# A change to a kernel

A Trainium2 kernel in Tile for eight cores. Each change is traced through the code before it is run; then its result is given, and at the end why.

## The inputs

From the reference program:

~~~python
D_MODEL = 2048
BATCH = 1
SEQ = 256
DEPTH = 2
N_META = 16
N_MIXERS = 2
N_SC_LAYERS = (DEPTH + 1) // 2
N_GDN_LAYERS = DEPTH // 2
SC_WIDTH = 3
GDN_NK = 16
GDN_NV = 32
GDN_DK = 128
GDN_DV = 128
GDN_QK_DIM = GDN_NK * GDN_DK
GDN_V_DIM = GDN_NV * GDN_DV
GDN_CONV_DIM = 2 * GDN_QK_DIM + GDN_V_DIM
GDN_PROJ_DIM = GDN_CONV_DIM + GDN_V_DIM + 2 * GDN_NV
GDN_CONV_WIDTH = 4
CHUNK = 64
D_FF = ((math.ceil(8 * D_MODEL / 3) + 255) // 256) * 256
NORM_EPS = 1e-6
L2_EPS = 1e-6
kernel_name = "hybrid_shortconv_gdn_meta"
_drawn_inputs = setup_float32
def setup_float32(seed: int = 0) -> dict:
    key = jax.random.key(0)
    ks = jax.random.split(key, 20)
    f32 = jnp.float32
    def nrm(k, shape, fan_in):
        return jax.random.normal(k, shape, f32) * (fan_in ** -0.5)
    def gain(k, shape):
        return 1.0 + 0.02 * jax.random.normal(k, shape, f32)
    return {
        "x": jax.random.normal(ks[0], (BATCH, SEQ, D_MODEL), f32),
        "meta_tokens": jax.random.normal(ks[1], (N_META, D_MODEL), f32),
        "mixer_norm": gain(ks[2], (DEPTH, D_MODEL)),
        "ffn_norm": gain(ks[3], (DEPTH, D_MODEL)),
        "sc_w_in": nrm(ks[4], (N_SC_LAYERS, D_MODEL, 3 * D_MODEL), D_MODEL),
        "sc_conv_w": nrm(ks[5], (N_SC_LAYERS, SC_WIDTH, D_MODEL), SC_WIDTH),
        "sc_w_out": nrm(ks[6], (N_SC_LAYERS, D_MODEL, D_MODEL), D_MODEL),
        "gdn_w_in": nrm(ks[7], (N_GDN_LAYERS, D_MODEL, GDN_PROJ_DIM), D_MODEL),
        "gdn_conv_w": nrm(ks[8], (N_GDN_LAYERS, GDN_CONV_WIDTH, GDN_CONV_DIM), GDN_CONV_WIDTH),
        "gdn_a_log": jnp.log(jax.random.uniform(ks[9], (N_GDN_LAYERS, GDN_NV), f32, 1.0, 16.0)),
        "gdn_dt_bias": 1.0 + 0.1 * jax.random.normal(ks[10], (N_GDN_LAYERS, GDN_NV), f32),
        "gdn_norm_w": gain(ks[11], (N_GDN_LAYERS, GDN_DV)),
        "gdn_w_out": nrm(ks[12], (N_GDN_LAYERS, GDN_V_DIM, D_MODEL), GDN_V_DIM),
        "ffn_w_gate": nrm(ks[13], (DEPTH, D_MODEL, D_FF), D_MODEL),
        "ffn_w_up": nrm(ks[14], (DEPTH, D_MODEL, D_FF), D_MODEL),
        "ffn_w_down": nrm(ks[15], (DEPTH, D_FF, D_MODEL), D_FF),
        "final_norm": gain(ks[16], (D_MODEL,)),
    }
def setup_float32(seed=0):
    import zlib
    import numpy as np
    out = dict(_drawn_inputs(seed))
    spreads = {}
    factors = {'ffn_norm': 3.412,
     'gdn_dt_bias': 64.0,
     'gdn_norm_w': 40.046,
     'final_norm': 8.417,
     'gdn_a_log': 8.0}
    for name, (base, spread) in spreads.items():
        noise = np.random.default_rng([zlib.crc32(name.encode()), seed]).standard_normal(out[name].shape)
        drawn = base * np.exp(spread * noise) if base else spread * noise
        out[name] = __import__('jax').numpy.asarray(drawn.astype(out[name].dtype))
    for name, factor in factors.items():
        out[name] = (out[name] * factor).astype(out[name].dtype)
    return out
def setup_inputs():
    return {k: jnp.asarray(v).astype(jnp.bfloat16) for k, v in setup_float32(0).items()}
~~~

## The kernel

This version passes the check below.

~~~python
import numpy as np
import concourse.bass as bass
from concourse import mybir
BF = mybir.dt.bfloat16
F32 = mybir.dt.float32
AF = mybir.ActivationFunctionType
ALU = mybir.AluOpType
ET = mybir.EngineType
G8 = [list(range(8))]
ALL = ("core_a", "core_b", "hbm")
NT = 272
EPS = 1e-6
RING = 9
CH = [(0, 16), (16, 128), (144, 128)]
def input_shard_spec():
    return {
        "x": (None, None, ALL),
        "meta_tokens": (None, ALL),
        "mixer_norm": (None, ALL),
        "ffn_norm": (None, ALL),
        "sc_conv_w": (None, None, ALL),
        "sc_w_out": (None, None, ALL),
        "gdn_a_log": (None, ALL),
        "gdn_dt_bias": (None, ALL),
        "gdn_w_out": (None, None, ALL),
        "ffn_w_gate": (None, None, ALL),
        "ffn_w_up": (None, None, ALL),
        "ffn_w_down": (None, None, ALL),
        "final_norm": (ALL,),
    }
def _consts():
    import ml_dtypes
    s = np.arange(128)[:, None]
    c = np.arange(128)[None, :]
    blocks = [-1.0 * (s == c), (s <= c), (s > c)]
    for l in range(7):
        b = 1 << l
        blocks.append((s // (2 * b) == c // (2 * b)) & (s // b % 2 == 0) & (c // b % 2 == 1))
    cb = np.concatenate([np.asarray(m, np.float32) for m in blocks], axis=1)
    return cb.astype(ml_dtypes.bfloat16), (s == c).astype(ml_dtypes.bfloat16)
def kernel(tc, ins, outs):
    nc = tc.nc
    from contextlib import ExitStack
    es = ExitStack()
    with es:
        _body(tc, nc, ins, outs, es)
def _body(tc, nc, ins, outs, es):
    wp = es.enter_context(tc.sbuf_pool(name="wp", bufs=1))
    xp = es.enter_context(tc.sbuf_pool(name="xp", bufs=1))
    cp = es.enter_context(tc.sbuf_pool(name="cp", bufs=1))
    lp = es.enter_context(tc.sbuf_pool(name="lp", bufs=1))
    pp = es.enter_context(tc.psum_pool(name="pp", bufs=1))
    def acc(name):
        return pp.tile([128, 512], F32, name=name, tag="acc", bufs=4)
    def msc(name, dt=F32):
        return pp.tile([128, 512 if dt == F32 else 1024], dt, name=name, tag="ms", bufs=4)
    mm = nc.tensor.matmul
    seq = {"prev": [], "cur": [], "cls": None}
    def nosync(d, p):
        tc.add_manual_dep(d.ins, p.ins.name, mybir.DependencyInfo(mybir.DependencyClass.NoSync, mybir.DependencyReason.DATA), reason="order")
    def act(cls, out, in_, fn, **kw):
        if cls != seq["cls"]:
            seq["prev"], seq["cur"], seq["cls"] = seq["cur"] or seq["prev"], [], cls
        d = nc.scalar.activation(out, in_, fn, **kw)
        for p in seq["prev"]:
            nosync(d, p)
        seq["cur"].append(d)
        return d
    def slab(tag, name):
        return xp.tile([128, 2176], BF, name=name, tag=tag)
    x, meta = ins["x"], ins["meta_tokens"]
    hraw12 = cp.tile([128, 2, 256], BF, name="hraw12")
    hraw0 = cp.tile([16, 256], BF, name="hraw0")
    hraw = [hraw0, hraw12[:, 0], hraw12[:, 1]]
    nc.sync.dma_start(out=hraw12[:], in_=x[0].rearrange("(n p) c -> p n c", p=128))
    dl = nc.scalar.dma_start
    cb_np, id_np = _consts()
    cbt = nc.inline_tensor(cb_np, name="cmask")
    idt = nc.inline_tensor(id_np, name="cident")
    idb_t = cp.tile([128, 128], BF, name="idb_t")
    rows = [lp.tile([16, 128], BF, name="rows_a"), lp.tile([48, 128], BF, name="rows_b")]
    for t in rows:
        nc.vector.memset(t[:], 0.0)
    R_MN, R_FN, R_SCC, R_GC, R_GN = 0, 4, 8, 14, 46
    dl(out=rows[0][0:4, :], in_=ins["mixer_norm"][:, :].rearrange("l (j p) -> (l j) p", p=128))
    nc.sync.dma_start(out=idb_t[:], in_=idt[:, :])
    dl(out=rows[0][4:8, :], in_=ins["ffn_norm"][:, :].rearrange("l (j p) -> (l j) p", p=128))
    nc.sync.dma_start(out=hraw0[:], in_=meta[:, :])
    dl(out=rows[0][8:14, :], in_=ins["sc_conv_w"][0].rearrange("t (j p) -> (t j) p", p=128))
    pid_s = nc.sync.partition_id()
    pid_v = nc.vector.partition_id()
    cb = cp.tile([128, 10, 128], BF, name="cb")
    ident, nident, tle, mgt = idb_t[:], cb[:, 0], cb[:, 1], cb[:, 2]
    alog = cp.tile([128, 4], BF, name="alog")
    dtb = cp.tile([128, 4], BF, name="dtb")
    fnb = cp.tile([128, 256], BF, name="fnb")
    def late_loads():
        dl = nc.sync.dma_start
        gcw = ins["gdn_conv_w"]
        for r0, k, o in ((0, 2, pid_s * 256), (8, 2, pid_s * 256 + 2048), (16, 4, pid_s * 512 + 4096)):
            for t in range(4):
                dl(out=rows[1][r0 + k * t:r0 + k * t + k, :], in_=gcw[0, t, bass.ds(o, 128 * k)].rearrange("(j p) -> j p", p=128))
        dl(out=rows[1][32:33, :], in_=ins["gdn_norm_w"][:, :])
        dl(out=cb[:], in_=cbt[:, :].rearrange("p (m c) -> p m c", m=10))
        dl(out=alog[:], in_=ins["gdn_a_log"][:, :].broadcast_to([128, 4]))
        dl(out=dtb[:], in_=ins["gdn_dt_bias"][:, :].broadcast_to([128, 4]))
        dl(out=fnb[:], in_=ins["final_norm"][:].rearrange("(o f) -> o f", o=1).broadcast_to([128, 256]))
    eps_t = cp.tile([128, 1], F32, name="eps_t")
    nc.vector.memset(eps_t[:], EPS)
    qeps_t = cp.tile([128, 1], F32, name="qeps_t")
    nc.vector.memset(qeps_t[:], 128.0 * EPS * EPS)
    ones_b = cp.tile([128, 128], BF, name="ones_b")
    nc.vector.memset(ones_b[:], 1.0)
    ones_f = cp.tile([8, 128], F32, name="ones_f")
    nc.vector.memset(ones_f[:], 1.0)
    wrm = cp.tile([128, 1], F32, name="wrm")
    nc.vector.memset(wrm[:], 1.0)
    wrm2 = cp.tile([128, 1], F32, name="wrm2")
    ea = cp.tile([128, 4], F32, name="ea")
    def preload(cls, fn):
        act(cls, wrm2[:], wrm[:], fn)
    preload("rs", AF.Abs_reciprocal_sqrt)
    specs = []
    def add(cols, fn, tag="w4", k=8):
        specs.append((cols, fn, tag, k))
        return len(specs) - 1
    def half(w, col, n, i):
        return lambda t: nc.sync.dma_start(out=t, in_=w[:, bass.ds(col, n)].rearrange("(r i p) c -> p i r c", i=2, p=128)[:, i])
    def half_s(w, c0, n, i):
        return lambda t: nc.sync.dma_start(out=t, in_=w[:, c0:c0 + n].rearrange("(r i p) c -> p i r c", i=2, p=128)[:, i])
    w_in = ins["sc_w_in"][0]
    S_IN = {}
    for wi in range(3):
        for i in range(2):
            S_IN[wi, i] = add(256, half(w_in, pid_s * 256 + wi * 2048, 256, i))
    S_OUT = [add(256, half_s(ins["sc_w_out"][0], 0, 256, i)) for i in range(2)]
    def add_ffn(l):
        wg, wu, wd = ins["ffn_w_gate"][l], ins["ffn_w_up"][l], ins["ffn_w_down"][l]
        gu4 = {}
        for i in range(2):
            gu4["g", i] = add(256, half_s(wg, 0, 256, i))
            gu4["u", i] = add(256, half_s(wu, 0, 256, i))
        def w7(i, q):
            def f(t):
                def src(w, a, b):
                    return w[:, a:b].rearrange("(r i p) c -> p i r c", i=2, p=128)[:, i, 4 * q:4 * q + 4]
                nc.sync.dma_start(out=t[:, :, 0:448], in_=src(wg, 256, 704))
                nc.sync.dma_start(out=t[:, :, 448:512], in_=src(wu, 640, 704))
                return nc.sync.dma_start(out=t[:, :, 512:896], in_=src(wu, 256, 640))
            return f
        gu7 = {}
        for i in range(2):
            for q in range(2):
                gu7[i, q] = add(896, w7(i, q), "w7", 4)
        def dn(j):
            n = 128 if j < 5 else 64
            return lambda t: nc.sync.dma_start(out=t[0:n], in_=wd.rearrange("(r q) c -> q r c", q=704)[128 * j:128 * j + n])
        dwn = [add(256, dn(j)) for j in range(6)]
        return gu4, gu7, dwn
    F0 = add_ffn(0)
    w_g = ins["gdn_w_in"][0]
    S_BA = add(64, lambda t: nc.sync.dma_start(out=t, in_=w_g[:, 12288:12352].rearrange("(t p) c -> p t c", p=128)), "wba", 16)
    S_K = [add(256, half(w_g, pid_s * 256 + 2048, 256, i)) for i in range(2)]
    S_Q = [add(256, half(w_g, pid_s * 256, 256, i)) for i in range(2)]
    S_V = [[add(256, half(w_g, pid_s * 512 + 4096 + 256 * h, 256, i)) for i in range(2)] for h in range(2)]
    S_Z = [[add(256, half(w_g, pid_s * 512 + 8192 + 256 * h, 256, i)) for i in range(2)] for h in range(2)]
    w_go = ins["gdn_w_out"][0]
    def gout(c):
        return lambda t: nc.sync.dma_start(out=t, in_=w_go[1024 * c:1024 * (c + 1), :].rearrange("(k p) c -> p k c", p=128))
    S_GO = [add(256, gout(c)) for c in range(4)]
    F1 = add_ffn(1)
    bufs = {"w4": RING, "w7": 4, "wba": 1}
    live = {"w4": 0, "w7": 0, "wba": 0}
    wt = {}
    state = {"next": 0}
    hist = []
    def pump(upto=None, limit=10 ** 6):
        while state["next"] < min(limit, len(specs)):
            j = state["next"]
            cols, fn, tag, k = specs[j]
            if live[tag] >= bufs[tag]:
                assert upto is None or j > upto, (j, upto, tag)
                break
            t = wp.tile([128, k, cols], BF, name=f"w{j}", tag=tag, bufs=bufs[tag])
            d = fn(t[:])
            if len(hist) >= 3:
                tc.add_manual_dep(d.ins, hist[-3].ins.name, mybir.DependencyInfo(mybir.DependencyClass.Sync, mybir.DependencyReason.DATA), reason="throttle")
            hist.append(d)
            wt[j] = t
            live[tag] += 1
            state["next"] += 1
    def W(j):
        if j not in wt:
            pump(j)
        return wt[j]
    def free(*js):
        for j in js:
            live[specs[j][2]] -= 1
        pump()
    pump(limit=6)
    late_loads()
    pump()
    hres = cp.tile([128, 2, NT], F32, name="hres")
    vec = cp.tile([128, 64], F32, name="vec")
    cdg = cp.tile([128, 38, 128], BF, name="cdg")
    def vectors(t, a, n, k, after=None):
        pv = msc("pv", BF)
        d = nc.tensor.transpose(pv[:, 0:n], t[:], ident[0:n, 0:n])
        if after is not None:
            nosync(d, after)
        nc.vector.tensor_copy(vec[:, a:a + k], pv[:, 0:k])
    def diags(a, b):
        nc.gpsimd.tensor_tensor(cdg[:, a:b], ident.unsqueeze(1).broadcast_to([128, b - a, 128]),
                                vec[:, R_SCC + a:R_SCC + b].unsqueeze(2).broadcast_to([128, b - a, 128]), ALU.mult)
    vectors(rows[0], 0, 16, 14)
    diags(0, 6)
    def rstd_of(ps_ap, n, scale, name):
        r = lp.tile([128, n], F32, name=name, tag="rstd", bufs=2)
        act("rs", r[:], ps_ap, AF.Abs_reciprocal_sqrt, bias=eps_t[:, 0:1], scale=scale)
        return r
    def xg(name, shape, dt=BF):
        return xp.tile(shape, dt, name=name)
    cc1_out = {"x0": slab("e0", "g_x0")[:].rearrange("p (r c) -> p r c", r=8), "x1": slab("e1", "g_x1")[:].rearrange("p (r c) -> p r c", r=8)}
    for nm in ["y0", "y1", "h10", "h11", "a0", "a1", "a2", "a3", "a4", "a5"]:
        cc1_out[nm] = slab("g_" + nm, "g_" + nm)[:].rearrange("p (r c) -> p r c", r=8)
    for nm in ["s0", "s1", "s2"]:
        cc1_out[nm] = xp.tile([8, NT], F32, name="g_" + nm, tag="g_" + nm)[:]
    cc1_names = list(cc1_out) + ["h20", "h21"]
    cc1_shared = list(cc1_out.values())
    cc1_out["h20"], cc1_out["h21"] = cc1_out["y0"], cc1_out["y1"]
    def send(cc, d, nm, src, m=128):
        dst = d[nm]
        k = list(d).index(nm)
        if len(dst.shape) == 2:
            inc = cc.remote_dma_broadcast_einops(dst[:], src, remote_sem=cc.sems[k], repeat="R p f -> S (R p) f")
        elif len(dst.shape) == 4:
            inc = cc.remote_dma_broadcast_einops(dst[:], src, remote_sem=cc.sems[k], repeat="R p a f -> S p R a f")
        else:
            inc = cc.remote_dma_broadcast_einops(dst[0:m], src, remote_sem=cc.sems[k], repeat="R p f -> S p R f")
        cc.wait_inc(cc.sems[k], inc, acquire=[dst[:] if len(dst.shape) == 2 else dst[0:m]])
    def h_out(cc, d, ps, i, n, wcol, names, stat_ps, o=0, first=False):
        hs = hres[:, i, o:o + n]
        if first:
            nc.vector.tensor_copy(hs, ps)
        else:
            nc.vector.tensor_tensor(hs, ps, hs, ALU.add)
        hw = lp.tile([128, n], BF, name="hw", tag="hw", bufs=4)
        nc.scalar.activation(hw[:], hs, AF.Copy, scale=vec[:, wcol + i:wcol + i + 1])
        if names[i] is not None:
            send(cc, d, names[i], hw[:])
        sq = lp.tile([128, n], BF, name="sq", tag="sq", bufs=2)
        nc.scalar.activation(sq[:], hs, AF.Square)
        mm(stat_ps[0:1, 0:n], lhsT=ones_b[:, 0:1], rhs=sq[:], start=(i == 0), stop=(i == 1))
        return hw
    def stat_out(cc, d, nm, stat_ps, n):
        st = lp.tile([1, n], F32, name="st", tag="st", bufs=2)
        nc.vector.tensor_copy(st[:], stat_ps[0:1, 0:n])
        send(cc, d, nm, st[:])
    def stat_in(d, nm, n, name):
        ps = msc("pstat")
        mm(ps[:, 0:n], lhsT=ones_f[:], rhs=d[nm][:], start=True, stop=True)
        return rstd_of(ps[:, 0:n], n, 1.0 / 2048, name)
    def glu(g_ps, u_ps, rs, n, pa, shift=0):
        m = pa
        gs = lp.tile([128, n], BF, name="gs", tag="gs", bufs=2)
        nc.vector.tensor_tensor(gs[0:m], g_ps, rs[0:m], ALU.mult)
        us = lp.tile([128, n], BF, name="us", tag="us", bufs=2)
        nc.vector.tensor_tensor(us[0:m], u_ps, rs[0:m], ALU.mult)
        sl = lp.tile([128, n], BF, name="sl", tag="sl", bufs=2)
        act("silu", sl[0:m], gs[0:m], AF.Silu)
        ac = lp.tile([128, n], BF, name="ac", tag="ac", bufs=3)
        nc.vector.tensor_tensor(ac[0:m], sl[0:m], us[0:m], ALU.mult)
        return ac
    def gu_w(F, j):
        gu4, gu7, _ = F
        if j < 2:
            return (lambda i, r: W(gu4["g", i])[:, r, 128 * j:128 * j + 128],
                    lambda i, r: W(gu4["u", i])[:, r, 128 * j:128 * j + 128])
        if j < 5:
            a = 128 * (j - 2)
            return (lambda i, r: W(gu7[i, r // 4])[:, r % 4, a:a + 128],
                    lambda i, r: W(gu7[i, r // 4])[:, r % 4, 512 + a:512 + a + 128])
        return (lambda i, r: W(gu7[i, r // 4])[:, r % 4, 384:512],)
    def ffn_gu(F, cc, d, hn, rs, n, names, last=True):
        gu4, gu7, _ = F
        for j in range(6):
            ws = gu_w(F, j)
            pss = [acc("gu") for _ in ws]
            for w, ps in zip(ws, pss):
                for i in range(2):
                    for r in range(8):
                        mm(ps[:, 0:n], lhsT=w(i, r), rhs=hn[i][:, r, 0:n], start=(i == 0 and r == 0), stop=(i == 1 and r == 7))
            if j < 5:
                ac = glu(pss[0][:, 0:n], pss[1][:, 0:n], rs, n, 128)
                send(cc, d, names[j], ac[:])
            else:
                ac = glu(pss[0][0:64, 0:n], pss[0][64:128, 0:n], rs, n, 64)
                send(cc, d, names[j], ac[0:64], 64)
            if last and j == 1:
                free(*gu4.values())
        if last:
            free(*gu7.values())
    with tc.collective(replica_groups=G8, shared_outs=cc1_shared, sems=len(cc1_out)) as cc:
        stp = msc("stp")
        for i in range(2):
            pt = pp.tile([128, 1024], BF, name="pt", tag="acc", bufs=4)
            for n in range(3):
                o, m = CH[n]
                nc.tensor.transpose(pt[:, o:o + m], hraw[n][0:m, i * 128:(i + 1) * 128], ident[0:m, 0:m])
            h_out(cc, cc1_out, pt[:, 0:NT], i, NT, R_MN, ["x0", "x1"], stp, first=True)
        stat_out(cc, cc1_out, "s0", stp, NT)
        rs0 = stat_in(cc1_out, "s0", NT, "rs0")
        rsq = lp.tile([128, NT], F32, name="rsq", tag="cv", bufs=2)
        nc.vector.tensor_tensor(rsq[:], rs0[:], rs0[:], ALU.mult)
        xT = [cc1_out["x0"], cc1_out["x1"]]
        for i in range(2):
            pss = []
            for wi in (1, 2, 0):
                ps = acc(f"sc{wi}")
                for ii in range(2):
                    for r in range(8):
                        lastmm = mm(ps[:, 0:NT], lhsT=W(S_IN[wi, ii])[:, r, 128 * i:128 * i + 128], rhs=xT[ii][:, r, :],
                           start=(ii == 0 and r == 0), stop=(ii == 1 and r == 7))
                pss.append(ps)
            pc, pu, pb = pss
            cs = lp.tile([128, NT], BF, name="cs", tag="gs", bufs=2)
            nc.vector.tensor_tensor(cs[:], pc[:, 0:NT], rsq[:], ALU.mult)
            cu = lp.tile([128, NT + 2], BF, name="cu", tag="cu", bufs=2)
            nc.vector.memset(cu[:, 0:2], 0.0)
            nc.vector.tensor_tensor(cu[:, 2:], pu[:, 0:NT], cs[:], ALU.mult)
            cv = msc("cv")
            for t in range(3):
                mm(cv[:, 0:NT], lhsT=cdg[:, 2 * t + i], rhs=cu[:, t:NT + t], start=(t == 0), stop=(t == 2))
            bs = lp.tile([128, NT], BF, name="bs", tag="bs", bufs=2)
            nc.vector.tensor_tensor(bs[:], pb[:, 0:NT], rs0[:], ALU.mult)
            y = lp.tile([128, NT], BF, name="y", tag="ac", bufs=3)
            nc.vector.tensor_tensor(y[:], cv[:, 0:NT], bs[:], ALU.mult)
            send(cc, cc1_out, f"y{i}", y[:])
        free(*S_IN.values())
        vectors(rows[1], 14, 48, 48, after=lastmm)
        diags(6, 22)
        diags(22, 38)
        yg = [cc1_out["y0"], cc1_out["y1"]]
        pm = [acc("so0"), acc("so1")]
        for ii in range(2):
            for m in range(2):
                for r in range(8):
                    d = mm(pm[m][:, 0:NT], lhsT=W(S_OUT[ii])[:, r, 128 * m:128 * m + 128], rhs=yg[ii][:, r, :],
                           start=(ii == 0 and r == 0), stop=(ii == 1 and r == 7))
                    if ii == 0 and r == 0:
                        nosync(d, lastmm)
        free(*S_OUT)
        stp = msc("stp")
        for m in range(2):
            h_out(cc, cc1_out, pm[m][:, 0:NT], m, NT, R_FN, ["h10", "h11"], stp)
        stat_out(cc, cc1_out, "s1", stp, NT)
        hn = [cc1_out["h10"], cc1_out["h11"]]
        rs1 = stat_in(cc1_out, "s1", NT, "rs1")
        ffn_gu(F0, cc, cc1_out, hn, rs1, NT, [f"a{j}" for j in range(6)])
        preload("rs", AF.Abs_reciprocal_sqrt)
        pm = [acc("dn0"), acc("dn1")]
        for m in range(2):
            for j in range(6):
                k = 128 if j < 5 else 64
                for r in range(8):
                    mm(pm[m][:, 0:NT], lhsT=W(F0[2][j])[0:k, r, 128 * m:128 * m + 128], rhs=cc1_out[f"a{j}"][0:k, r, :],
                       start=(j == 0 and r == 0), stop=(j == 5 and r == 7))
            if m == 1:
                free(*F0[2])
        stp = msc("stp")
        for m in range(2):
            h_out(cc, cc1_out, pm[m][:, 0:NT], m, NT, R_MN + 2, ["h20", "h21"], stp)
        stat_out(cc, cc1_out, "s2", stp, NT)
    hn = [cc1_out["h20"], cc1_out["h21"]]
    live["w7"] += 4
    w7t = [wp.tile([128, 4, 896], BF, name=f"gw{q}", tag="w7", bufs=4) for q in range(4)]
    gq = [t[:].rearrange("p a b -> p (a b)").rearrange("p (l h c) -> p l h c", l=7, h=4) for t in w7t]
    x0t = lp.tile([16, 4, 4, 16], BF, name="x0t")
    uv0 = lp.tile([16, 2, 4, 16], BF, name="uv0")
    XM = {0: [x0t[:, l] for l in range(4)], 1: [gq[0][:, l] for l in range(7)], 2: [gq[1][:, l] for l in range(7)]}
    U = {0: uv0[:, 0], 1: gq[2][:, 0], 2: gq[2][:, 1]}
    V = {0: uv0[:, 1], 1: gq[2][:, 2], 2: gq[2][:, 3]}
    NB = {0: None, 1: gq[2][:, 4], 2: gq[2][:, 5]}
    nb0 = lp.tile([16, 4, 16], BF, name="nb0")
    NB[0] = nb0[:]
    nc.gpsimd.memset(x0t[:], 0.0)
    nc.gpsimd.memset(w7t[0][:], 0.0)
    nc.gpsimd.memset(w7t[1][:], 0.0)
    for n, (o, m) in enumerate(CH):
        for t in (U[n], V[n]):
            nc.gpsimd.tensor_copy(t, ident[0:m, 0:m].unsqueeze(1).broadcast_to([m, 4, m]))
    rs2 = stat_in(cc1_out, "s2", NT, "rs2")
    ptk = msc("ptk")
    for n, (o, m) in enumerate(CH):
        mm(ptk[0:m, n:n + 1], lhsT=cc1_out["s2"][:, o:o + m], rhs=ones_f[0:8, 0:1], start=True, stop=True)
    rtok = lp.tile([128, 3], F32, name="rtok")
    nc.vector.memset(rtok[:], 1.0)
    act("rs", rtok[0:16, 0:1], ptk[0:16, 0:1], AF.Abs_reciprocal_sqrt, bias=eps_t[0:16, 0:1], scale=1.0 / 2048)
    act("rs", rtok[:, 1:3], ptk[:, 1:3], AF.Abs_reciprocal_sqrt, bias=eps_t[:, 0:1], scale=1.0 / 2048)
    def proj(sts, col, name, o=0):
        ps = acc(name)
        for ii in range(2):
            for r in range(8):
                mm(ps[:, 0:NT - o], lhsT=W(sts[ii])[:, r, col:col + 128], rhs=hn[ii][:, r, o:NT], start=(ii == 0 and r == 0), stop=(ii == 1 and r == 7))
        return ps
    def conv_silu(ps, r0, st, out):
        pd = lp.tile([128, NT + 3], BF, name="pd", tag="pd", bufs=3)
        nc.vector.memset(pd[:, 0:3], 0.0)
        nc.vector.tensor_tensor(pd[:, 3:], ps[:, 0:NT], rs2[:], ALU.mult)
        cv = acc("cvp")
        for t in range(4):
            mm(cv[:, 0:NT], lhsT=cdg[:, r0 - R_SCC + st * t], rhs=pd[:, t:NT + t], start=(t == 0), stop=(t == 3))
        act("silu", out, cv[:, 0:NT], AF.Silu)
    kT = lp.tile([128, 2, NT], BF, name="kT")
    qT = lp.tile([128, 2, NT], BF, name="qT")
    vT = lp.tile([128, 4, NT], BF, name="vT")
    zT = lp.tile([128, 4, 256], BF, name="zT")
    bat = lp.tile([128, 3, 2, 4], F32, name="bat")
    nc.vector.memset(bat[:], 0.0)
    pba = msc("pba")
    for n, (o, m) in enumerate(CH):
        for ii in range(2):
            for r in range(8):
                mm(pba[0:m, 64 * n:64 * n + 64], lhsT=hn[ii][:, r, o:o + m], rhs=W(S_BA)[:, 2 * r + ii, :],
                   start=(ii == 0 and r == 0), stop=(ii == 1 and r == 7))
    for n, (o, m) in enumerate(CH):
        nc.vector.tensor_scalar(bat[0:m, n], pba[0:m, 64 * n:64 * n + 64].rearrange("p (a h) -> p a h", a=2)[:, :, bass.ds(pid_v * 4, 4)],
                                rtok[0:m, n:n + 1], None, op0=ALU.mult)
    free(S_BA)
    pk = [proj(S_K, 128 * h, "pk") for h in range(2)]
    free(*S_K)
    for h in range(2):
        conv_silu(pk[h], R_GC + 8 + h, 2, kT[:, h])
    for h in range(2):
        sq = lp.tile([128, NT], BF, name="sq2", tag="sq", bufs=2)
        nc.vector.tensor_tensor(sq[:], kT[:, h], kT[:, h], ALU.mult)
        ps = msc("pn")
        mm(ps[:, 0:NT], lhsT=ones_b[:], rhs=sq[:], start=True, stop=True)
        r = rstd_of(ps[:, 0:NT], NT, 1.0, "rl2")
        nc.vector.tensor_tensor(kT[:, h], kT[:, h], r[:], ALU.mult)
    bb, ba_ = bat[:, :, 0], bat[:, :, 1]
    sa = lp.tile([128, 3, 4], F32, name="sa")
    nc.vector.tensor_tensor(sa[:], ba_, dtb[:].unsqueeze(1).broadcast_to([128, 3, 4]), ALU.add)
    sn = lp.tile([128, 3, 4], F32, name="sn")
    act("sp", sn[:], sa[:], AF.Softplus)
    act("exp", ea[:], alog[:], AF.Exp)
    beta = lp.tile([128, 3, 4], F32, name="beta")
    act("exp", beta[:], bb, AF.Tanh, scale=0.5)
    nc.vector.tensor_scalar(beta[:], beta[:], 1.0, 0.5, op0=ALU.add, op1=ALU.mult)
    nbeta = lp.tile([128, 3, 4], F32, name="nbeta")
    nc.vector.tensor_scalar(nbeta[:], beta[:], -1.0, None, op0=ALU.mult)
    gt = lp.tile([128, 3, 4], F32, name="gt")
    nc.vector.scalar_tensor_tensor(gt[:], sn[:], -1.0, ea[:].unsqueeze(1).broadcast_to([128, 3, 4]), ALU.mult, ALU.mult)
    ghi = lp.tile([128, 3, 4], BF, name="ghi")
    nc.vector.tensor_copy(ghi[:], gt[:])
    glo = lp.tile([128, 3, 4], BF, name="glo")
    nc.vector.tensor_tensor(glo[:], gt[:], ghi[:], ALU.subtract)
    DT, EGB = {}, {}
    for n, (o, m) in enumerate(CH):
        rhs = []
        for q, (eng, gg) in enumerate(((nc.vector, ghi), (nc.gpsimd, glo))):
            t = gq[3][:, 2 * n + q]
            eng.tensor_tensor(t[0:m, :, 0:m], tle[0:m, 0:m].unsqueeze(1).broadcast_to([m, 4, m]),
                              gg[0:m, n].unsqueeze(2).broadcast_to([m, 4, m]), ALU.mult)
            rhs.append(t)
        ps = msc("pd")
        pv_ = ps[:, :].rearrange("p (h c) -> p h c", h=4)
        for q, t in enumerate(rhs):
            mm(pv_[0:m, :, 0:m], lhsT=mgt[0:m, 0:m], rhs=t[0:m, :, 0:m], start=(q == 0), stop=(q == 1))
        DT[n] = lp.tile([128, 4, 128], BF, name=f"dt{n}")
        act("exp", DT[n][0:m, :, 0:m], pv_[0:m, :, 0:m], AF.Exp)
        if n > 0:
            ps2 = msc("pg")
            for q, t in enumerate(rhs):
                mm(ps2[:], lhsT=ones_b[0:m, :], rhs=t[0:m], start=(q == 0), stop=(q == 1))
            EGB[n] = lp.tile([128, 4, 128], BF, name=f"egb{n}")
            act("exp", EGB[n][:], ps2[:].rearrange("p (h c) -> p h c", h=4), AF.Exp)
    preload("silu", AF.Silu)
    def heads(t):
        return t.rearrange("p (a b) c -> p a b c", a=2)
    def v4(ps):
        return ps[:].rearrange("p (h c) -> p h c", h=4)
    for n, (o, m) in enumerate(CH):
        ps = msc("pkk")
        for h in range(2):
            mm(ps[0:m, 128 * h:128 * h + m], lhsT=kT[:, h, o:o + m], rhs=kT[:, h, o:o + m], start=True, stop=True)
        for h in range(4):
            a = 128 * (h // 2)
            nc.vector.scalar_tensor_tensor(NB[n][:, h, :], ps[0:m, a:a + m], nbeta[0:m, n, h:h + 1], DT[n][0:m, h, 0:m], ALU.mult, ALU.mult)
    BL = {0: []}
    for l in range(4):
        t = lp.tile([16, 4, 16], BF, name=f"bl0{l}")
        nc.vector.tensor_tensor(t[:], NB[0], cb[0:16, 3 + l, 0:16].unsqueeze(1).broadcast_to([16, 4, 16]), ALU.mult)
        BL[0].append(t[:])
    bsl = {n: [slab(tg, "bl_" + tg)[:, 0:2048].rearrange("p (l h c) -> p l h c", l=4, h=4) for tg in tgs]
           for n, tgs in ((1, ("g_a2", "g_a3")), (2, ("g_a4", "g_a5")))}
    for n in (1, 2):
        BL[n] = [bsl[n][l // 4][:, l % 4] for l in range(7)]
    for l in range(7):
        for n in (1, 2):
            (nc.vector if l < 3 else nc.gpsimd).tensor_tensor(BL[n][l], NB[n], cb[:, 3 + l].unsqueeze(1).broadcast_to([128, 4, 128]), ALU.mult)
    def cols(t, l, bit):
        return t.rearrange("p h (g two b) -> p h g two b", two=2, b=1 << l)[:, :, :, bit]
    def hcols(t, l, bit):
        return t.rearrange("p (g two b) -> p g two b", two=2, b=1 << l)[:, :, bit]
    for l in range(7):
        for n, (o, m) in enumerate(CH):
            if 1 << l >= m:
                continue
            b, hm = 1 << l, m // 2
            def pview(t):
                return t[0:m, 0:4 * hm].rearrange("p (h g b) -> p h g b", h=4, b=b)
            px = msc("px")
            for h in range(4):
                mm(pview(px)[:, h], lhsT=BL[n][l][:, h, :], rhs=hcols(V[n][:, h], l, 0), start=True, stop=True)
            xm = XM[n][l]
            nc.scalar.activation(cols(xm, l, 0), pview(px), AF.Copy)
            last = 2 * b >= m
            vc, uc = cols(V[n], l, 0), cols(U[n], l, 1)
            if l == 0:
                nc.vector.tensor_tensor(vc, vc, cols(xm, l, 0), ALU.add)
            elif not last:
                pw = msc("pw")
                for h in range(4):
                    mm(pview(pw)[:, h], lhsT=U[n][:, h], rhs=hcols(xm[:, h], l, 0), start=True, stop=True)
            pu = msc("pu")
            for h in range(4):
                mm(pview(pu)[:, h], lhsT=ident[0:m, 0:m], rhs=hcols(U[n][:, h], l, 1), start=True, stop=False)
                mm(pview(pu)[:, h], lhsT=xm[:, h], rhs=hcols(U[n][:, h], l, 1), start=False, stop=True)
            if l > 0 and not last:
                nc.vector.tensor_tensor(vc, vc, pview(pw), ALU.add)
            nc.scalar.activation(uc, pview(pu), AF.Copy)
    QKT, KTL, VTOK, QG, KG = {}, {}, {}, {}, {}
    for h in range(4):
        conv_silu(proj(S_V[h // 2], 128 * (h % 2), "pvv"), R_GC + 16 + h, 4, vT[:, h])
        if h % 2:
            free(*S_V[h // 2])
    q2 = lp.tile([128, 2, 256], BF, name="q2")
    for h in range(2):
        conv_silu(proj(S_Q, 128 * h, "pq"), R_GC + h, 2, qT[:, h])
        nc.scalar.activation(q2[:, h], qT[:, h, 16:NT], AF.Square, scale=0.128)
    free(*S_Q)
    for n, (o, m) in enumerate(CH):
        pt = msc("ptv", BF)
        for h in range(4):
            nc.tensor.transpose(pt[0:m, 128 * h:128 * h + 128], vT[:, h, o:o + m], ident)
        VTOK[n] = lp.tile([128, 4, 128], BF, name=f"vtok{n}")
        nc.scalar.activation(VTOK[n][0:m], pt[0:m, 0:512].rearrange("p (h c) -> p h c", h=4), AF.Copy)
        if n < 2:
            pt = msc("ptk", BF)
            for h in range(2):
                nc.tensor.transpose(pt[0:m, 128 * h:128 * h + 128], kT[:, h, o:o + m], ident)
            wk = lp.tile([128, 4], F32, name=f"wk{n}")
            nc.vector.tensor_tensor(wk[0:m], DT[n][0:m, :, m - 1], (beta if n == 0 else nbeta)[0:m, n], ALU.mult)
            KTL[n] = lp.tile([128, 4, 128], BF, name=f"ktl{n}")
            nc.vector.tensor_tensor(heads(KTL[n][0:m]),
                                    pt[0:m, 0:256].rearrange("p (a c) -> p a c", a=2).unsqueeze(2).broadcast_to([m, 2, 2, 128]),
                                    heads(wk[0:m].unsqueeze(2)).broadcast_to([m, 2, 2, 128]), ALU.mult)
        if n > 0:
            dm = gq[3][:, 6] if n == 1 else gq[2][:, 6]
            nc.gpsimd.tensor_tensor(dm, DT[n][:], tle.unsqueeze(1).broadcast_to([128, 4, 128]), ALU.mult)
            nc.gpsimd.tensor_tensor(dm, dm, nbeta[:, n].unsqueeze(2).broadcast_to([128, 4, 128]), ALU.mult)
            KG[n] = lp.tile([128, 4, 128], BF, name=f"kg{n}")
            nc.gpsimd.tensor_tensor(heads(KG[n][:]), kT[:, :, o:o + m].unsqueeze(2).broadcast_to([128, 2, 2, 128]), heads(EGB[n][:]), ALU.mult)
            ps = msc("pqk")
            for h in range(2):
                mm(ps[0:m, 128 * h:128 * h + m], lhsT=kT[:, h, o:o + m], rhs=qT[:, h, o:o + m], start=True, stop=True)
            QKT[n] = lp.tile([128, 4, 128], BF, name=f"qkt{n}")
            nc.vector.tensor_tensor(heads(QKT[n][:]), ps[0:m, 0:256].rearrange("p (a c) -> p a c", a=2).unsqueeze(2).broadcast_to([m, 2, 2, m]),
                                    heads(dm), ALU.mult)
            QG[n] = lp.tile([128, 4, 128], BF, name=f"qg{n}")
            nc.gpsimd.tensor_tensor(heads(QG[n][:]), qT[:, :, o:o + m].unsqueeze(2).broadcast_to([128, 2, 2, 128]), heads(EGB[n][:]), ALU.mult)
    live["w7"] -= 4
    pump()
    cc2_out = {}
    sl2 = {}
    def view(tag, q, r, c):
        if tag not in sl2:
            sl2[tag] = slab(tag, "t_" + tag)
        return sl2[tag][:, q * 1024:q * 1024 + r * c].rearrange("p (r c) -> p r c", r=r)
    for hf in range(2):
        for a in range(2):
            cc2_out[f"o{hf}{a}"] = view([["g_y0", "g_y1"], ["g_h10", "g_h11"]][hf][a], 0, 16, 128).rearrange("p (r a) c -> p r a c", a=2)
        for i in range(2):
            cc2_out[f"h{hf}{i}"] = view(f"e{hf}", i, 8, 128)
        cc2_out[f"s{hf}"] = xp.tile([8, 128], F32, name=f"g_s{hf}", tag=f"g_s3{hf}")[:]
        for j in range(6):
            cc2_out[f"a{hf}{j}"] = view([["g_a2", "g_a3", "e2"], ["g_a4", "g_a5", "e3"]][hf][j // 2], j % 2, 8, 128)
        cc2_out[f"f{hf}"] = view(["g_a0", "g_a1"][hf], 0, 8, 258)
    def split_copy(dst, src):
        nc.scalar.activation(dst[:, 0:2], src[:, 0:2], AF.Copy)
        nc.vector.tensor_copy(dst[:, 2:4], src[:, 2:4])
    with tc.collective(replica_groups=G8, shared_outs=[t[:] for t in cc2_out.values()], sems=len(cc2_out)) as cc:
        S = None
        SS, VN = {0: None}, {}
        for n, (o, m) in enumerate(CH):
            if S is None:
                R = VTOK[n]
            else:
                ps = msc("pks")
                for h in range(4):
                    mm(v4(ps)[:, h], lhsT=nident, rhs=VTOK[n][:, h], start=True, stop=False)
                    mm(v4(ps)[:, h], lhsT=KG[n][:, h], rhs=S[:, h], start=False, stop=True)
                R = lp.tile([128, 4, 128], BF, name=f"R{n}", tag="R", bufs=2)
                split_copy(R, v4(ps))
            ps = msc("pvn")
            for h in range(4):
                mm(v4(ps)[0:m, h], lhsT=U[n][0:m, h, 0:m], rhs=R[0:m, h], start=True, stop=True)
            vn = lp.tile([128, 4, 128], BF, name=f"vn{n}", tag="vn", bufs=3)
            split_copy(vn[0:m], v4(ps)[0:m])
            Sn = None
            if n < 2:
                ps = msc("psn")
                if S is not None:
                    Sg = lp.tile([128, 4, 128], BF, name="Sg")
                    nc.gpsimd.tensor_tensor(Sg[:], S[:], EGB[n][:, :, m - 1:m].broadcast_to([128, 4, 128]), ALU.mult)
                for h in range(4):
                    if S is not None:
                        mm(v4(ps)[:, h], lhsT=ident, rhs=Sg[:, h], start=True, stop=False)
                    mm(v4(ps)[:, h], lhsT=KTL[n][0:m, h], rhs=vn[0:m, h], start=(S is None), stop=True)
                Sn = lp.tile([128, 4, 128], BF, name=f"S{n}")
                split_copy(Sn, v4(ps))
            SS[n + 1], VN[n] = Sn, vn
            S = Sn
        for h in range(4):
            ps = proj(S_Z[h // 2], 128 * (h % 2), "pz", 16)
            zs = lp.tile([128, 256], BF, name="zs", tag="zs", bufs=2)
            nc.vector.tensor_tensor(zs[:], ps[:, 0:256], rs2[:, 16:NT], ALU.mult)
            act("silu", zT[:, h], zs[:], AF.Silu)
            if h % 2:
                free(*S_Z[h // 2])
        preload("rs", AF.Abs_reciprocal_sqrt)
        for n, (o, m) in enumerate(CH):
            S, vn = SS[n], VN[n]
            if n > 0:
                for a in range(2):
                    c0 = 128 * (n - 1)
                    po = msc("po")
                    pov = po[:, 0:256].rearrange("p (h c) -> p h c", h=2)
                    for hh in range(2):
                        h = 2 * a + hh
                        mm(pov[:, hh], lhsT=S[:, h], rhs=QG[n][:, h], start=True, stop=False)
                        mm(pov[:, hh], lhsT=vn[:, h], rhs=QKT[n][:, h], start=False, stop=True)
                    sq = lp.tile([128, 2, 128], BF, name="osq", tag="osq", bufs=2)
                    nc.scalar.activation(sq[:], pov, AF.Square)
                    pq = acc("pon")
                    mm(pq[:, 0:256], lhsT=ones_b[:], rhs=q2[:, a, c0:c0 + 128].unsqueeze(1).broadcast_to([128, 2, 128]), start=True, stop=False)
                    mm(pq[:, 0:256], lhsT=ones_b[:], rhs=sq[:], start=False, stop=True)
                    ro = lp.tile([128, 2, 128], F32, name="oro", tag="oro", bufs=2)
                    act("rs", ro[:], pq[:, 0:256].rearrange("p (h c) -> p h c", h=2), AF.Abs_reciprocal_sqrt, bias=qeps_t[:, 0:1], scale=1.0 / 128)
                    on = lp.tile([128, 2, 128], BF, name="on", tag="on", bufs=2)
                    nc.vector.tensor_tensor(on[:], pov, ro[:], ALU.mult)
                    of = lp.tile([128, 2, 128], BF, name="of", tag="of", bufs=2)
                    nc.vector.scalar_tensor_tensor(of[:], zT[:, 2 * a:2 * a + 2, c0:c0 + 128], vec[:, R_GN:R_GN + 1], on[:], ALU.mult, ALU.mult)
                    send(cc, cc2_out, f"o{n - 1}{a}", of[:])
        for hf in range(2):
            o = CH[hf + 1][0]
            og = [cc2_out[f"o{hf}{a}"] for a in range(2)]
            stp = msc("stp")
            hws = []
            for m in range(2):
                ps = acc("go")
                for a in range(2):
                    for r in range(8):
                        for j in (2 * a, 2 * a + 1):
                            kt = 4 * r + j
                            mm(ps[:, 0:128], lhsT=W(S_GO[kt // 8])[:, kt % 8, 128 * m:128 * m + 128], rhs=og[a][:, r, j % 2, :],
                               start=(kt == 0), stop=(kt == 31))
                h_out(cc, cc2_out, ps[:, 0:128], m, 128, R_FN + 2, [f"h{hf}0", f"h{hf}1"], stp, o=o)
            if hf == 1:
                free(*S_GO)
            stat_out(cc, cc2_out, f"s{hf}", stp, 128)
        rs3 = {}
        for hf in range(2):
            hn1 = [cc2_out[f"h{hf}0"], cc2_out[f"h{hf}1"]]
            rs3[hf] = stat_in(cc2_out, f"s{hf}", 128, f"rs3{hf}")
            ffn_gu(F1, cc, cc2_out, hn1, rs3[hf], 128, [f"a{hf}{j}" for j in range(6)], last=(hf == 1))
        preload("rs", AF.Abs_reciprocal_sqrt)
        for hf in range(2):
            o = CH[hf + 1][0]
            hb = lp.tile([128, 2, 128], BF, name=f"hb{hf}", tag="hb", bufs=1)
            nc.vector.tensor_copy(hb[:], hres[:, :, o:o + 128])
            ps = acc("fin")
            for i in range(2):
                mm(ps[:, 128 * i:128 * i + 128], lhsT=hb[:, i], rhs=ident, start=(i == 0), stop=False, skip_group_check=True)
            for j in range(6):
                k = 128 if j < 5 else 64
                for r in range(8):
                    mm(ps[:, 0:256], lhsT=cc2_out[f"a{hf}{j}"][0:k, r, :], rhs=W(F1[2][j])[0:k, r, :],
                       start=False, stop=(j == 5 and r == 7), skip_group_check=True)
            ft = lp.tile([128, 258], BF, name=f"ft{hf}", tag="ft", bufs=2)
            fs = lp.tile([128, 1], F32, name=f"fs{hf}")
            jk = lp.tile([128, 256], BF, name=f"jk{hf}", tag="jk", bufs=1)
            nc.scalar.activation(jk[:], ps[:, 0:256], AF.Square, accum_out=fs[:])
            nc.vector.tensor_tensor(ft[:, 0:256], ps[:, 0:256], fnb[:], ALU.mult)
            nc.vector.tensor_copy(ft[:, 256:257], fs[:])
            nc.vector.tensor_tensor(ft[:, 257:258], fs[:], ft[:, 256:257], ALU.subtract)
            send(cc, cc2_out, f"f{hf}", ft[:])
            fg = cc2_out[f"f{hf}"]
            tot = lp.tile([128, 1], F32, name=f"tot{hf}")
            nc.vector.reduce_sum(tot[:], fg[:, :, 256:258], axis=mybir.AxisListType.XY)
            rf = lp.tile([128, 1], F32, name=f"rf{hf}")
            act("rs", rf[:], tot[:], AF.Abs_reciprocal_sqrt, bias=eps_t[:, 0:1], scale=1.0 / 2048)
            ot = slab(f"g_y{hf}", f"ot{hf}")[:, 0:2048].rearrange("p (r c) -> p r c", r=8)
            nc.vector.tensor_scalar(ot[:], fg[:, :, 0:256], rf[:, 0:1], None, op0=ALU.mult)
            nc.sync.dma_start(out=outs[0][0, 128 * hf:128 * hf + 128, :], in_=ot.rearrange("p r c -> p (r c)"))
~~~

## The check

Each version is built for the chip and then run in the instruction-level simulator with its race detector on. The run must end, and the outputs must be finite and agree with the reference within bounds. A version can fail by a data race, a semaphore race, a deadlock, NaN or inf, wrong values, a read of memory that it has not written, or a refusal by the build. The simulator fills memory that was never written with NaN and refuses most reads of bytes that still belong to an earlier tile. Tile gives a tile its slot at its first write; tiles of one tag take their slots in the order in which the code first writes them, while other ready work may be reordered; a deadlock over slots is found when the kernel is built.

## Change 1, to the kernel above

~~~diff
--- before.py
+++ after.py
@@ -183,8 +183,9 @@
                 break
             t = wp.tile([128, k, cols], BF, name=f"w{j}", tag=tag, bufs=bufs[tag])
             d = fn(t[:])
-            if len(hist) >= 3:
-                tc.add_manual_dep(d.ins, hist[-3].ins.name, mybir.DependencyInfo(mybir.DependencyClass.Sync, mybir.DependencyReason.DATA), reason="throttle")
+            lag = 3 if j < 8 else 2
+            if len(hist) >= lag:
+                tc.add_manual_dep(d.ins, hist[-lag].ins.name, mybir.DependencyInfo(mybir.DependencyClass.Sync, mybir.DependencyReason.DATA), reason="throttle")
             hist.append(d)
             wt[j] = t
             live[tag] += 1
@@ -209,6 +210,8 @@
         if after is not None:
             nosync(d, after)
         nc.vector.tensor_copy(vec[:, a:a + k], pv[:, 0:k])
+        if after is not None:
+            nc.vector.tensor_scalar(vec[:, a:a + 32], vec[:, a:a + 32], 0.5, None, op0=ALU.mult)
     def diags(a, b):
         nc.gpsimd.tensor_tensor(cdg[:, a:b], ident.unsqueeze(1).broadcast_to([128, b - a, 128]),
                                 vec[:, R_SCC + a:R_SCC + b].unsqueeze(2).broadcast_to([128, b - a, 128]), ALU.mult)
@@ -403,14 +406,22 @@
             for r in range(8):
                 mm(ps[:, 0:NT - o], lhsT=W(sts[ii])[:, r, col:col + 128], rhs=hn[ii][:, r, o:NT], start=(ii == 0 and r == 0), stop=(ii == 1 and r == 7))
         return ps
+    pdt = [lp.tile([128, NT + 3], BF, name=f"pd{q}") for q in range(3)]
+    pdc = [0]
+    for t in pdt:
+        nc.vector.memset(t[:, 0:3], 0.0)
+    def silu_half(out, u, n, cls="exp"):
+        th = lp.tile([128, n], F32, name="th", tag="th", bufs=2)
+        act(cls, th[:], u, AF.Tanh)
+        nc.vector.scalar_tensor_tensor(out, th[:], 1.0, u, ALU.add, ALU.mult)
     def conv_silu(ps, r0, st, out):
-        pd = lp.tile([128, NT + 3], BF, name="pd", tag="pd", bufs=3)
-        nc.vector.memset(pd[:, 0:3], 0.0)
+        pd = pdt[pdc[0] % 3]
+        pdc[0] += 1
         nc.vector.tensor_tensor(pd[:, 3:], ps[:, 0:NT], rs2[:], ALU.mult)
         cv = acc("cvp")
         for t in range(4):
             mm(cv[:, 0:NT], lhsT=cdg[:, r0 - R_SCC + st * t], rhs=pd[:, t:NT + t], start=(t == 0), stop=(t == 3))
-        act("silu", out, cv[:, 0:NT], AF.Silu)
+        silu_half(out, cv[:, 0:NT], NT)
     kT = lp.tile([128, 2, NT], BF, name="kT")
     qT = lp.tile([128, 2, NT], BF, name="qT")
     vT = lp.tile([128, 4, NT], BF, name="vT")
@@ -427,22 +438,15 @@
         nc.vector.tensor_scalar(bat[0:m, n], pba[0:m, 64 * n:64 * n + 64].rearrange("p (a h) -> p a h", a=2)[:, :, bass.ds(pid_v * 4, 4)],
                                 rtok[0:m, n:n + 1], None, op0=ALU.mult)
     free(S_BA)
-    pk = [proj(S_K, 128 * h, "pk") for h in range(2)]
-    free(*S_K)
-    for h in range(2):
-        conv_silu(pk[h], R_GC + 8 + h, 2, kT[:, h])
-    for h in range(2):
-        sq = lp.tile([128, NT], BF, name="sq2", tag="sq", bufs=2)
-        nc.vector.tensor_tensor(sq[:], kT[:, h], kT[:, h], ALU.mult)
-        ps = msc("pn")
-        mm(ps[:, 0:NT], lhsT=ones_b[:], rhs=sq[:], start=True, stop=True)
-        r = rstd_of(ps[:, 0:NT], NT, 1.0, "rl2")
-        nc.vector.tensor_tensor(kT[:, h], kT[:, h], r[:], ALU.mult)
     bb, ba_ = bat[:, :, 0], bat[:, :, 1]
     sa = lp.tile([128, 3, 4], F32, name="sa")
     nc.vector.tensor_tensor(sa[:], ba_, dtb[:].unsqueeze(1).broadcast_to([128, 3, 4]), ALU.add)
     sn = lp.tile([128, 3, 4], F32, name="sn")
     act("sp", sn[:], sa[:], AF.Softplus)
+    pk = [proj(S_K, 128 * h, "pk") for h in range(2)]
+    free(*S_K)
+    for h in range(2):
+        conv_silu(pk[h], R_GC + 8 + h, 2, kT[:, h])
     act("exp", ea[:], alog[:], AF.Exp)
     beta = lp.tile([128, 3, 4], F32, name="beta")
     act("exp", beta[:], bb, AF.Tanh, scale=0.5)
@@ -475,61 +479,85 @@
                 mm(ps2[:], lhsT=ones_b[0:m, :], rhs=t[0:m], start=(q == 0), stop=(q == 1))
             EGB[n] = lp.tile([128, 4, 128], BF, name=f"egb{n}")
             act("exp", EGB[n][:], ps2[:].rearrange("p (h c) -> p h c", h=4), AF.Exp)
-    preload("silu", AF.Silu)
+    for h in range(2):
+        sq = lp.tile([128, NT], BF, name="sq2", tag="sq", bufs=2)
+        nc.vector.tensor_tensor(sq[:], kT[:, h], kT[:, h], ALU.mult)
+        ps = msc("pn")
+        mm(ps[:, 0:NT], lhsT=ones_b[:], rhs=sq[:], start=True, stop=True)
+        r = rstd_of(ps[:, 0:NT], NT, 1.0, "rl2")
+        nc.vector.tensor_tensor(kT[:, h], kT[:, h], r[:], ALU.mult)
+    preload("exp", AF.Tanh)
     def heads(t):
         return t.rearrange("p (a b) c -> p a b c", a=2)
     def v4(ps):
         return ps[:].rearrange("p (h c) -> p h c", h=4)
-    for n, (o, m) in enumerate(CH):
+    bsl = {n: [slab(tg, "bl_" + tg)[:, 0:2048].rearrange("p (l h c) -> p l h c", l=4, h=4) for tg in tgs]
+           for n, tgs in ((1, ("g_a2", "g_a3")), (2, ("g_a4", "g_a5")))}
+    bl0 = lp.tile([16, 4, 4, 16], BF, name="bl0")
+    BL = {0: [bl0[:, l] for l in range(4)]}
+    for n in (1, 2):
+        BL[n] = [bsl[n][l // 4][:, l % 4] for l in range(7)]
+    def mask_b(n, l, eng):
+        m = CH[n][1]
+        eng.tensor_tensor(BL[n][l], NB[n], cb[0:m, 3 + l, 0:m].unsqueeze(1).broadcast_to([m, 4, m]), ALU.mult)
+    for n in (1, 2, 0):
+        o, m = CH[n]
         ps = msc("pkk")
         for h in range(2):
             mm(ps[0:m, 128 * h:128 * h + m], lhsT=kT[:, h, o:o + m], rhs=kT[:, h, o:o + m], start=True, stop=True)
         for h in range(4):
             a = 128 * (h // 2)
             nc.vector.scalar_tensor_tensor(NB[n][:, h, :], ps[0:m, a:a + m], nbeta[0:m, n, h:h + 1], DT[n][0:m, h, 0:m], ALU.mult, ALU.mult)
-    BL = {0: []}
+        if n > 0:
+            mask_b(n, 0, nc.vector)
+    for l in range(1, 7):
+        for n in (1, 2):
+            mask_b(n, l, nc.vector if l < 3 else nc.gpsimd)
     for l in range(4):
-        t = lp.tile([16, 4, 16], BF, name=f"bl0{l}")
-        nc.vector.tensor_tensor(t[:], NB[0], cb[0:16, 3 + l, 0:16].unsqueeze(1).broadcast_to([16, 4, 16]), ALU.mult)
-        BL[0].append(t[:])
-    bsl = {n: [slab(tg, "bl_" + tg)[:, 0:2048].rearrange("p (l h c) -> p l h c", l=4, h=4) for tg in tgs]
-           for n, tgs in ((1, ("g_a2", "g_a3")), (2, ("g_a4", "g_a5")))}
-    for n in (1, 2):
-        BL[n] = [bsl[n][l // 4][:, l % 4] for l in range(7)]
-    for l in range(7):
-        for n in (1, 2):
-            (nc.vector if l < 3 else nc.gpsimd).tensor_tensor(BL[n][l], NB[n], cb[:, 3 + l].unsqueeze(1).broadcast_to([128, 4, 128]), ALU.mult)
+        mask_b(0, l, nc.vector)
     def cols(t, l, bit):
         return t.rearrange("p h (g two b) -> p h g two b", two=2, b=1 << l)[:, :, :, bit]
     def hcols(t, l, bit):
         return t.rearrange("p (g two b) -> p g two b", two=2, b=1 << l)[:, :, bit]
-    for l in range(7):
-        for n, (o, m) in enumerate(CH):
-            if 1 << l >= m:
+    def pv3(t, m, l, k):
+        return t[0:m, k * 2 * m:(k + 1) * 2 * m].rearrange("p (h g b) -> p h g b", h=4, b=1 << l)
+    def level(l, ns, pool):
+        lastl = {n: (2 << l) >= CH[n][1] for n in ns}
+        pa = {n: pool(n) for n in ns}
+        for n in ns:
+            m = CH[n][1]
+            for h in range(4):
+                mm(pv3(pa[n], m, l, 0)[:, h], lhsT=BL[n][l][:, h, :], rhs=hcols(V[n][:, h], l, 0), start=True, stop=True)
+        for n in ns:
+            nc.scalar.activation(cols(XM[n][l], l, 0), pv3(pa[n], CH[n][1], l, 0), AF.Copy)
+        for n in ns:
+            m, vc = CH[n][1], cols(V[n], l, 0)
+            if l == 0:
+                nc.vector.tensor_tensor(vc, vc, cols(XM[n][l], l, 0), ALU.add)
+            elif not lastl[n]:
+                for h in range(4):
+                    mm(pv3(pa[n], m, l, 1)[:, h], lhsT=U[n][:, h], rhs=hcols(XM[n][l][:, h], l, 0), start=True, stop=True)
+        for n in ns:
+            if l > 0 and not lastl[n]:
+                vc = cols(V[n], l, 0)
+                nc.vector.tensor_tensor(vc, vc, pv3(pa[n], CH[n][1], l, 1), ALU.add)
+        for n in ns:
+            m, uc = CH[n][1], cols(U[n], l, 1)
+            if n == 0:
+                for h in range(4):
+                    mm(pv3(pa[n], m, l, 2)[:, h], lhsT=XM[n][l][:, h], rhs=hcols(U[n][:, h], l, 1), start=True, stop=True)
+                nc.vector.tensor_tensor(uc, uc, pv3(pa[n], m, l, 2), ALU.add)
                 continue
-            b, hm = 1 << l, m // 2
-            def pview(t):
-                return t[0:m, 0:4 * hm].rearrange("p (h g b) -> p h g b", h=4, b=b)
-            px = msc("px")
-            for h in range(4):
-                mm(pview(px)[:, h], lhsT=BL[n][l][:, h, :], rhs=hcols(V[n][:, h], l, 0), start=True, stop=True)
-            xm = XM[n][l]
-            nc.scalar.activation(cols(xm, l, 0), pview(px), AF.Copy)
-            last = 2 * b >= m
-            vc, uc = cols(V[n], l, 0), cols(U[n], l, 1)
-            if l == 0:
-                nc.vector.tensor_tensor(vc, vc, cols(xm, l, 0), ALU.add)
-            elif not last:
-                pw = msc("pw")
-                for h in range(4):
-                    mm(pview(pw)[:, h], lhsT=U[n][:, h], rhs=hcols(xm[:, h], l, 0), start=True, stop=True)
             pu = msc("pu")
             for h in range(4):
-                mm(pview(pu)[:, h], lhsT=ident[0:m, 0:m], rhs=hcols(U[n][:, h], l, 1), start=True, stop=False)
-                mm(pview(pu)[:, h], lhsT=xm[:, h], rhs=hcols(U[n][:, h], l, 1), start=False, stop=True)
-            if l > 0 and not last:
-                nc.vector.tensor_tensor(vc, vc, pview(pw), ALU.add)
-            nc.scalar.activation(uc, pview(pu), AF.Copy)
+                mm(pv3(pu, m, l, 0)[:, h], lhsT=ident[0:m, 0:m], rhs=hcols(U[n][:, h], l, 1), start=True, stop=False)
+                mm(pv3(pu, m, l, 0)[:, h], lhsT=XM[n][l][:, h], rhs=hcols(U[n][:, h], l, 1), start=False, stop=True)
+            nc.scalar.activation(uc, pv3(pu, m, l, 0), AF.Copy)
+    for l in range(7):
+        level(l, (1, 2), lambda n: msc("pa"))
+    pa0 = msc("pa0")
+    for l in range(4):
+        level(l, (0,), lambda n: pa0)
     QKT, KTL, VTOK, QG, KG = {}, {}, {}, {}, {}
     for h in range(4):
         conv_silu(proj(S_V[h // 2], 128 * (h % 2), "pvv"), R_GC + 16 + h, 4, vT[:, h])
@@ -625,8 +653,8 @@
         for h in range(4):
             ps = proj(S_Z[h // 2], 128 * (h % 2), "pz", 16)
             zs = lp.tile([128, 256], BF, name="zs", tag="zs", bufs=2)
-            nc.vector.tensor_tensor(zs[:], ps[:, 0:256], rs2[:, 16:NT], ALU.mult)
-            act("silu", zT[:, h], zs[:], AF.Silu)
+            nc.vector.scalar_tensor_tensor(zs[:], ps[:, 0:256], 0.5, rs2[:, 16:NT], ALU.mult, ALU.mult)
+            silu_half(zT[:, h], zs[:], 256)
             if h % 2:
                 free(*S_Z[h // 2])
         preload("rs", AF.Abs_reciprocal_sqrt)
~~~

### Trace

1. The hunks in order.
   - `pump`: the throttle lag is 3 for `j < 8`, else 2.
   - `vectors`: a second-call-only halving of `vec[:, 14:46]`.
   - `pdt`: three persistent `pd0..pd2` tiles replace tag `pd`; `silu_half` is new, with a new tag `th` (F32, bufs=2). `conv_silu` uses both.
   - The K projections and convs move behind Softplus.
   - The K normalisation moves behind DT/EGB, and a Tanh preload replaces the Silu preload.
   - `bl0` replaces four tiles, `mask_b` is new, and NB is built in order 1, 2, 0.
   - `level` replaces the doubling loop; it uses `pa`, `pu` and `pa0` in tag `ms`.
   - Z gate: a 0.5 factor and `silu_half`.

2. Throttle. Can load j wait on itself? At j=8, `hist[-2]` is load 6; at j=40 it is load 38. Every edge points to an earlier DMA on the same queue, and at j=0 or 1 `len(hist) >= 3` is false. There is no cycle, only less overlap.

3. Halving. `vectors(rows[1], 14, 48, 48, after=lastmm)` writes vec 14..61, then halves 14..45. `R_GC` is 14 and `R_GN` is 46, so the norm gain keeps its value. `diags(6, 22)` reads vec 14..29 and `diags(22, 38)` reads 30..45, both traced later and ordered by dependencies on `vec`. The first call has `after=None`, so norm and short-conv vectors are untouched. The conv result is u = x/2, and `(tanh(u)+1)*u` equals x·sigmoid(x). The factor is exact in bf16.

4. `silu_half` operands. `scalar_tensor_tensor(out, th[:], 1.0, u, ...)` has `th` in SBUF and u in PSUM for conv: one PSUM tensor input, legal on VectorE per the Trainium skill's PSUM page. For Z, `ps*0.5*rs2` also has one PSUM input, and the Tanh reads SBUF. All of `th` is written before it is read.

5. `pdt`. Does the pad survive reuse? Eight convs use slots 0,1,2,0,1,2,0,1; each writes only `pd[:, 3:]`, and columns 0..2 keep the memset zeros. The rewrite on trip 3 waits on trip 0's four matmuls through the access history. The names pd0..pd2 are distinct, as with `rows_a` and `rows_b`, so no slot is shared.

6. ACT order edges. Classes now run rs, sp, exp (K Tanh, Exp, beta, DT, EGB), rs (rl2), exp. Every edge points to an earlier traced instruction. Softplus needs `bat` and `dtb`, not kT. Tag `rstd` holds rs2 to the Z section; both `rl2` tiles pass through the other slot, the second after the first is read. No loop. `kT` is normalised before `pkk` reads it.

7. Tag `acc`: pk0, pk1, cvp0, cvp1 make four; each cvp is released after Tanh and the multiply. These need no further slot.

8. `mask_b`: for n=0, m=16, `cb[0:16, 3+l, 0:16]`, `bl0[:, l]` and NB[0] all have shape [16,4,16]. For n=1,2, l=0..6 index `bsl[n][l // 4][:, l % 4]`, all written. NB[n] is written for all four heads before its masks. GpSimd gets only SBUF operands.

9. `level` in PSUM. `pv3` takes columns k·2m to (k+1)·2m. With m=128, k=0 is 0..255 and k=1 is 256..511, inside one bank. With m=16, k=0,1,2 take 0..95. Does `start=True` on k=1 damage k=0? The skill says it clears bits, not data, and those groups are closed single matmuls. The `pu` pair accumulates head by head in a separate tile. Tile orders accesses of different engines to one bank.

10. `level` trips. At l=0: x into XM, V gains x, then U. At l=3: pw uses `U[n]` before U is rewritten, as in the old order. At l=6, `2 << 6` is 128, so V is skipped. For n=0, l=3, `2 << 3` is 16, so V is skipped. Chunk 0 computes U += XMᵀU by a PSUM product and a vector add, the same algebra as identity accumulation. XM's other columns come from the early memsets.

11. Tag `ms`: a level holds pa1, pa2, pu1, pu2, exactly four. The next pa needs only earlier tiles released by finished reads. `pa0` is alone through four levels and asks for no `pu`. No slot deadlock appears.

12. Space. The tag `th` is new and nothing shrinks: `pd` stays 3·576, and four 128-byte tiles became one of 512. Growth is 2·1088 = 2176 B per partition. The total must be formed, with 32-byte rounding.
   - wp: 9·4096 + 4·7168 + 2048 = 67584.
   - xp: 14 slabs (e0..e3, y0, y1, h10, h11, a0..a5) of 4352 = 60928, plus 3·1088 and 2·512: 65216.
   - cp: hraw 1536, idb 256, cb 2560, alog/dtb 64, fnb 512, eps pair 64, ones 768, wrm/wrm2/ea 96, hres 2176, vec 256, cdg 9728: 18016.

13. lp before the change.
   - rows 512, rstd 2176, hw 2176, sq 1088, st 2176, gs/us/sl 3264, ac 1632, cv 2176, cu 1152, bs 1088: 17440.
   - x0t, uv0, nb0, rtok 928; pd 1728; kT, qT, vT, zT 6400; bat 96; five small F32 320; ghi/glo 64: 26976.
   - DT 3072, EGB 2048, bl0 512, q2 1024, VTOK 3072, wk 64, KTL/KG/QKT/QG 8192: 44960.
   - R 2048, vn 3072, Sg 1024, S0/S1 2048, zs 1024, osq 1024, oro 2048, on 1024, of 1024, hb 512, ft 1088, fs 64, jk 512, tot/rf 128: 61600.

14. The sum before is 67584 + 65216 + 18016 + 61600 = 212416. The Trainium skill's SBUF page gives 224 KiB active less 16 KiB of descriptor scratch, 208 KiB = 212992. The passing version leaves 576 B. With `th` the sum is 214592, over by 1600 B. All four pools stay open to the end, and each tag keeps its own slots, so disjoint lifetimes alone do not recover the bytes here. The only doubt is the exact limit, which the skill gives as approximate.

15. Weighing. Arithmetic, slots, banks and ordering all close. The riskiest access otherwise is the `pa` bank shared by k=0 and k=1, closed by step 9. The one remaining fault is the `th` pair overflowing SBUF, met when pools are laid out, before any run. The forecast is a refusal for space, with the limit's exact value as the uncertainty.

Verdict before the run: the build refuses it (chance of passing: 35 in 100).

### Result

The version was refused by the build.

~~~text
ValueError: Not enough space for pool "lp" with 62.28125 kb per partition, max_allocated=0 in MemoryType.SB. There was 60.5625 kb per partition left
Pool allocated at kernel.py:60
~~~

## Trying a fix

Steps 12 to 14 found it: tag `th` adds 2176 B, and `lp` needs 63776 B (62.28125 kb) against 62016 B left (60.5625 kb), 1760 B over. A repair must supply two F32 slots without new space; `cv`, used only by `rsq`, already has them.

~~~diff
--- before.py
+++ after.py
@@ -412,5 +412,5 @@
         nc.vector.memset(t[:, 0:3], 0.0)
     def silu_half(out, u, n, cls="exp"):
-        th = lp.tile([128, n], F32, name="th", tag="th", bufs=2)
+        th = lp.tile([128, n], F32, name="th", tag="cv", bufs=2)
         act(cls, th[:], u, AF.Tanh)
         nc.vector.scalar_tensor_tensor(out, th[:], 1.0, u, ALU.add, ALU.mult)
~~~

`lp` falls to 61600 B, 416 B below the 62016 B left. The last reads of `rsq` are the two `cs` products, long before the first `th`, and each `th` is released by its multiply, so two slots cannot lock. F32 stays, which protects tanh + 1 near zero. The main risk is a fault in `level` or in the moved K work that the refusal hid, though steps 3 to 11 close on recount. Chance of passing: 83 in 100.

The patched version passed the check.

The pass confirms that `lp` fits once `th` takes the two slots of `cv`, and that the build, race checks and values hold with the rest of the change kept; the patched version was not run on a chip. The patch cures the fault for the check. It gives up no part of the change, and F32 stays. The "must" before the run is too strict: freeing at least 1760 B elsewhere in the SBUF pools would also have made room for `th`. No other place needs mending. The hunks were run only together.

## Why change 1 failed

The deciding rule is that each tag reserves `bufs` slots of its largest tile, whether or not their uses overlap in time, and that a pool must fit in what the pools before it leave. It comes from the tile sizes in the code together with the message. Before the change these lines needed no such tile: `AF.Silu` wrote its output directly from `cv` or `zs`, which kept `lp` just inside the limit.

On a chip. The build refuses this version, so no program exists and nothing reaches a chip.

The trace in hindsight. The forecast of a refusal for space was right, and steps 12 to 14 decided it. Step 14 is false in two numbers. "The passing version leaves 576 B": it is 62016 − 61600 = 416 B. "over by 1600 B": it is 63776 − 62016 = 1760 B. Both took 212992 B as the limit. The listed sizes of `wp`, `xp` and `cp` recount to 150816 B, which with the message's 62016 B gives 212832 B, 160 B less; the printed code does not show where those 160 B go. The pass of the patched version found no fault in the values, slots and banks that steps 2 to 11 traced.

To carry over. When a change adds a tag to a pool in a nearly full SBUF, multiply its largest tile by `bufs` and add up every pool in bytes. Treat a limit derived from 208 KiB as approximate, since here the build had 160 B less. A tag whose tiles are no longer read can lend its slots to a later tile that is no larger than they are, as the smaller Z-gate `th` shows.
